# A change to a kernel

A Trainium2 kernel in Tile. Each change is traced through the code before it is run; then its result is given, and at the end why.

## The inputs

From the reference program:

~~~python
D_MODEL = 1024
BATCH = 1
SEQ = 2048
DEPTH = 1
DEC_BATCH = 8
DEC_SEQ = 4
PAST_LEN = 2048
PAGE_SIZE = 128
MIX_W = D_MODEL
M_WIDTH = MIX_W // 2
M_HEADS = 4
M_DV = M_WIDTH // M_HEADS
M_DK = M_DV // 2
QK_W = 2 * M_HEADS * M_DK
CONV_W = 4
CHUNK = 128
A_WIDTH = MIX_W - M_WIDTH
A_HEADS = 8
A_HD = A_WIDTH // A_HEADS
A_KV = 2
A_GROUP = A_HEADS // A_KV
KV_W = A_KV * A_HD
WINDOW = 128
D_FF = 4 * D_MODEL
P_DIM = 256
PROJ_W = QK_W + 2 * M_WIDTH + 2 * M_HEADS + A_WIDTH + 2 * KV_W
EPS = 1e-6
kernel_name = "hymba_mlstm_swa_sink_decode_step"
F32 = jnp.float32
_drawn_inputs = setup_inputs
def setup_inputs(seed: int = 0) -> dict:
    key = jax.random.key(seed)
    ks = jax.random.split(key, 26)
    def nrm(k, shape, s):
        return jax.random.normal(k, shape, F32) * s
    def gain(k, width):
        return 1.0 + 0.1 * jax.random.normal(k, (DEPTH, width), F32)
    b_i = nrm(ks[0], (DEPTH, M_HEADS), 0.1)
    b_f = 3.0 + nrm(ks[1], (DEPTH, M_HEADS), 0.5)
    return {
        'x_prompt': nrm(ks[2], (BATCH, SEQ, D_MODEL), 1.0),
        'x_sample': nrm(ks[3], (DEC_BATCH, DEC_SEQ, D_MODEL), 1.0),
        'p_prompt': nrm(ks[4], (DEPTH, BATCH, SEQ, P_DIM), 1.0),
        'p_sample': nrm(ks[5], (DEPTH, DEC_BATCH, DEC_SEQ, P_DIM), 1.0),
        'state_mlstm_c': nrm(ks[6], (DEPTH, DEC_BATCH, M_HEADS, M_DK, M_DV), 0.5),
        'state_mlstm_n': nrm(ks[7], (DEPTH, DEC_BATCH, M_HEADS, M_DK), 1.0),
        'state_mlstm_m': nrm(ks[8], (DEPTH, DEC_BATCH, M_HEADS), 1.0),
        'state_mlstm_conv': nrm(ks[9], (DEPTH, DEC_BATCH, CONV_W - 1, QK_W), 1.0),
        'cache_swa_k': nrm(ks[10], (DEPTH, DEC_BATCH, WINDOW, A_KV, A_HD), 1.0),
        'cache_swa_v': nrm(ks[11], (DEPTH, DEC_BATCH, WINDOW, A_KV, A_HD), 1.0),
        'norm_mix_pre': gain(ks[12], D_MODEL),
        'w_in': nrm(ks[13], (DEPTH, D_MODEL, PROJ_W), D_MODEL ** -0.5),
        'b_gates': jnp.concatenate([b_i, b_f], axis=-1),
        'conv_w': nrm(ks[14], (DEPTH, CONV_W, QK_W), CONV_W ** -0.5),
        'mlstm_norm': gain(ks[15], M_WIDTH),
        'attn_sinks': nrm(ks[16], (DEPTH, A_HEADS), 1.0),
        'attn_norm': gain(ks[17], A_WIDTH),
        'w_out': nrm(ks[18], (DEPTH, MIX_W, D_MODEL), MIX_W ** -0.5),
        'norm_mix_post': gain(ks[19], D_MODEL),
        'norm_ffn_pre': gain(ks[20], D_MODEL),
        'w_up': nrm(ks[21], (DEPTH, D_MODEL, D_FF), D_MODEL ** -0.5),
        'w_down': nrm(ks[22], (DEPTH, D_FF, D_MODEL), D_FF ** -0.5),
        'norm_ffn_post': gain(ks[23], D_MODEL),
        'w_pgate': nrm(ks[24], (DEPTH, D_MODEL, D_MODEL), D_MODEL ** -0.5),
        'w_pproj': nrm(ks[25], (DEPTH, P_DIM, D_MODEL), P_DIM ** -0.5),
    }
def setup_inputs(seed=0):
    import zlib
    import numpy as np
    out = dict(_drawn_inputs(seed))
    spreads = {}
    factors = {}
    for name, (base, spread) in spreads.items():
        noise = np.random.default_rng([zlib.crc32(name.encode()), seed]).standard_normal(out[name].shape)
        drawn = base * np.exp(spread * noise) if base else spread * noise
        out[name] = __import__('jax').numpy.asarray(drawn.astype(out[name].dtype))
    for name, factor in factors.items():
        out[name] = (out[name] * factor).astype(out[name].dtype)
    return out
~~~

## The kernel

This version passes the check below. Parts that the changes do not touch are left out, as marked.

~~~python
from contextlib import ExitStack
import numpy as np
import concourse.bass as bass
import concourse.tile as tile
from concourse import mybir
from concourse._compat import with_exitstack
F32 = mybir.dt.float32
F32R = mybir.dt.float32r
BF16 = mybir.dt.bfloat16
AF = mybir.ActivationFunctionType
ALU = mybir.AluOpType
PSUM = bass.MemoryType.PSUM
DRAM = bass.MemoryType.DRAM
P = 128
D = 1024
SEQ = 2048
NB = SEQ // P
KT = D // P
DB = 8
DT = 4
NS = DB * DT
MH = 4
MK = 64
MV = 128
AH = 8
AD = 64
WIN = 128
FF = 4096
PD = 256
EPS = 1e-6
BIG = 1e30
O_QK, O_V, O_O, O_G, O_QA, O_KA, O_VA = 0, 512, 1024, 1536, 1544, 2056, 2184
CHUNKS = ((0, 1, 2), (3, 4, 5), (6, 7, 8), (9, 10, 11), (12, 13), (14, 15))
GROUPS = (
# ... lines 35 to 38 left out
CMAX = 3
HS = NS // 2
UW = CMAX * P
WT = 528
FS = 2
QB = 5
SPACE = 6.0
MPACE = 3.0
GBUF = 2
UENG = "d", "d", "ppp", "ppp", "", "p", "pp"
FAST = 4, 2, 2
TSP = 1.4
WBUF = 5
WIDE = 4
DECW = 20.0
DECF = 1.0
UPW = 7.0, 7.0
UPS = 2.8, 3.5
XTW = 2.5, 2.5
XTS = 2.8, 2.8
LBUF = 3
MIXW = 6.0
LODVE = 2
STEPS = FF // (FS * P)
LOOK = 0
LOOKR = 0
def shape_constants():
# ... lines 66 to 82 left out
    kp = np.concatenate([np.tile(np.arange(WIN), DB), WIN + np.tile(np.arange(DT), DB)])
# ... lines 84 to 106 left out
    return np.ascontiguousarray(a, np.float32), np.ascontiguousarray(b, np.float32)
def bc(ap, axis, n):
    v = ap.unsqueeze(axis)
    shape = list(v.shape)
    shape[axis] = n
    return v.broadcast_to(tuple(shape))
class Flow:
    def __init__(self, tc):
        self.tc, self.pe, self.t, self.sides = tc, tc.nc.tensor, 0.0, []
    def issue(self, ins, out, x, passes):
        self.tc.keep_in_program_order(ins)
        n = 1
        for d in list(out.shape)[1:]:
            n *= d
        us = max(0.107, passes * n / 2400.0)
        self.t += us / 2 if out.shape[0] == 64 and passes == 4 else us
    def matmul(self, out, lhsT, rhs, start, stop):
        ins = self.pe.matmul(out, lhsT, rhs, start=start, stop=stop)
        self.issue(ins, out, rhs, 1 if rhs.dtype == F32R else 4)
    def transpose(self, out, src, ident):
        self.issue(self.pe.transpose(out, src, ident), out, src, 2)
    def side(self):
        s = Side()
        self.sides.append(s)
        return s
    def step(self, s):
        while s.gens:
            try:
                s.ready = self.t + next(s.gens[0])
                return
            except StopIteration:
                s.gens.pop(0)
    def tick(self):
        for s in self.sides:
            if s.gens and s.ready <= self.t:
                self.step(s)
    def wait(self, us):
        end = self.t + us
        while self.t < end:
            r = [s.ready for s in self.sides if s.gens]
            t = min(r + [end])
            if t >= end:
                self.t = end
                return
            self.t = max(self.t, t)
            self.tick()
    def drain(self, s):
        while s.gens:
            if s.ready > self.t:
                self.wait(s.ready - self.t)
            self.step(s)
class Side:
    def __init__(self):
        self.gens, self.ready = [], 0.0
    def add(self, gen):
        self.gens.append(gen)
@with_exitstack
def hybrid_layer(ctx: ExitStack, tc: tile.TileContext, A, O):
# ... lines 165 to 181 left out
    const = ctx.enter_context(tc.tile_pool(name="const", bufs=1))
    dram = ctx.enter_context(tc.tile_pool(name="dram", bufs=1, space=DRAM))
    ps_mm = ctx.enter_context(tc.tile_pool(name="ps_mm", bufs=3, space=PSUM))
    ps_s = ctx.enter_context(tc.tile_pool(name="ps_s", bufs=2, space=PSUM))
    ps_m = ctx.enter_context(tc.tile_pool(name="ps_m", bufs=2, space=PSUM))
    ps_o = ctx.enter_context(tc.tile_pool(name="ps_o", bufs=1, space=PSUM))
    def psum(pool_, nm):
        return pool_.tile([P, 512], F32, tag="ps", name=nm)
    def split(hi, lo, src):
        act.copy(hi, src)
        dve.tensor_tensor(lo, src, hi.bitcast(F32), ALU.subtract)
    def split_gain(hi, lo, src, g):
        n = src.shape[2]
        t = jp.tile([P, 4, P], F32, tag="g", name="g" + tname(), bufs=GBUF)[: src.shape[0], : src.shape[1], :n]
        dve.tensor_tensor(t, src, bc(g, 2, n), ALU.mult)
        act.copy(hi, t)
        dve.tensor_tensor(lo, t, hi.bitcast(F32), ALU.subtract)
# ... lines 199 to 201 left out
    def weng():
        nonlocal turns
        turns += 1
        return dve if turns % LODVE == 0 else pool
    def wsplit(hi, lo, src, eng=None):
        act.copy(hi, src)
        (eng or weng()).tensor_tensor(lo, src, hi.bitcast(F32), ALU.subtract)
    class Ring:
        def __init__(self, es, nm, raws, pairs):
            self.nm = nm
            self.raw = es.enter_context(tc.tile_pool(name=nm + "raw", bufs=raws))
            self.pair = es.enter_context(tc.tile_pool(name=nm + "pair", bufs=pairs))
            self.n = 0
            self.plan, self.ready = None, []
        def product(self, i, src):
            if i == 0:
                self.n += 1
                self.blocks = []
                for e in range(2):
                    t = self.wide.tile([P, KT // 2, 2 * P], F32, tag="w", name=f"{self.nm}b{self.n}{e}")
# ... lines 222 to 236 left out
        def block(self, src, eng):
            self.n += 1
            v = []
            for t in "hl":
                t = self.pair.tile([P, WT], F32R, tag=t, name=f"{self.nm}{t}{self.n}")
                v.append(t[:, :512].rearrange("p (k n) -> p k n", k=4))
            wsplit(*v, src, eng)
            return v
        def take(self, n=1):
            while len(self.ready) < n + (LOOK if n > 2 else LOOKR):
                make = next(self.plan, None)
                if make is None:
                    break
                self.ready.append(make())
            out, self.ready = self.ready[:n], self.ready[n:]
            return out
        def tiles(self):
            self.n += 1
            r = self.raw.tile([P, WT], F32, tag="r", name=f"{self.nm}r{self.n}")
            h = self.pair.tile([P, WT], F32R, tag="h", name=f"{self.nm}h{self.n}")
            l = self.pair.tile([P, WT], F32R, tag="l", name=f"{self.nm}l{self.n}")
            return r, h, l
        def row(self, src, n):
            r, h, l = self.tiles()
            dma(r[:, :n], src)
            wsplit(h[:, :n], l[:, :n], r[:, :n])
            return h, l
        def heads(self, src, j, n):
            r, h, l = self.tiles()
            for s in range(2):
                o = s * 256 + j * AD
                dma(r[s * AD : (s + 1) * AD, :n], src[o : o + AD])
            wsplit(h[:, :n], l[:, :n], r[:, :n])
            return h, l
        def multi(self, srcs, kn, n):
            r, h, l = self.tiles()
            v = [t[:, : kn * n].rearrange("p (k n) -> p k n", k=kn) for t in (r, h, l)]
            for off, w, s in srcs:
                dma(v[0][:, :, off : off + w], s)
            wsplit(h[:, : kn * n], l[:, : kn * n], r[:, : kn * n])
            return v[1], v[2]
        def pairs(self, segs):
            r, h, l = self.tiles()
            v = r[:, :512].rearrange("p (k n) -> p k n", k=2)
            for off, src in segs:
                dma(v[:, :, off : off + 128], src)
            rv = r[:, :512].rearrange("p (k s j c) -> p k s j c", k=2, s=2, j=2)
            hv, lv = (t[:, :512].rearrange("p (k j s c) -> p k j s c", k=2, s=2, j=2) for t in (h, l))
            for s in range(2):
                wsplit(hv[:, :, :, s], lv[:, :, :, s], rv[:, :, s])
            return [t[:, :512].rearrange("p (k n) -> p k n", k=2) for t in (h, l)]
    small = ctx.enter_context(tc.tile_pool(name="small", bufs=6))
    ring = Ring(ctx, "w", 5, 7)
    def rows2(k, o, n):
        return w_in[k * P : (k + 2) * P, o : o + n].rearrange("(k p) n -> p k n", p=P)
# ... lines 292 to 337 left out
    tpA = ctx.enter_context(tc.tile_pool(name="tpA", bufs=1))
    jp = ctx.enter_context(tc.tile_pool(name="jp", bufs=1))
    es_proj = ExitStack()
    xpool = es_proj.enter_context(tc.tile_pool(name="xpool", bufs=3))
    xq = {}
    def load_x(src, n, nm):
        x = xpool.tile([P, D], F32, tag="x", name=nm)
        dma(x[:n], src)
        return x
    xq[0] = load_x(xp[0:P, :], P, "x0")
    nca = A["const_a"].shape[1]
    ident = const.tile([P, P], F32, name="ident")
    dma(ident, A["const_a"][:, 0:P])
    nhalf = const.tile([P, 1], F32, name="nhalf")
    pool.memset(nhalf, -0.5)
    ones = const.tile([P, 1], F32, name="ones")
    pool.memset(ones, 1.0)
    rsa = const.tile([P, NB], F32, name="rsa")
    rq = const.tile([P, NB + 1, 2], F32, name="rq")
    prow = const.tile([32, P], F32, name="prow")
    pcol = const.tile([P, 32], F32, name="pcol")
# ... lines 359 to 361 left out
    bi = const.tile([MH, 2], F32, name="bi")
    sink = const.tile([P, AH], F32, name="sink")
# ... lines 364 to 377 left out
    def row_rstd(x, n, dim, tag, nm):
        t = small.tile([P, 3], F32, tag="rs" + tag, name=nm + "t")
        junk = jp.tile([P, D], BF16, tag="j", name=nm + "j", bufs=2)
        act.activation(junk[:n, :dim], x, AF.Square, accum_out=t[:n, 0:1])
        dve.tensor_scalar(t[:n, 1:2], t[:n, 0:1], 1.0 / dim, EPS, ALU.mult, ALU.add)
        pool.tensor_tensor(t[:n, 2:3], t[:n, 1:2], nhalf[:n], ALU.pow)
        return t[:, 2:3]
    class Chunk:
        def __init__(self, pool_, nm):
            self.h, self.l = (
                [pool_.tile([P, KT // 2, UW], F32R, tag=f"{t}{e}", name=f"{nm}{t}{e}") for e in range(2)]
                for t in "hl"
            )
        def at(self, k, c):
            return self.h[k // 4][:, k % 4, c], self.l[k // 4][:, k % 4, c]
        def part(self, e, c):
            return self.h[e][:, :, c], self.l[e][:, :, c]
    def transpose_split(src, hi, lo, pool_, nm, g=None):
        n = src.shape[1] // P
        v = psum(pool_, nm + "t")[:, : n * P].rearrange("p (k t) -> p k t", k=n)
        for i in range(n):
            pe.transpose(v[:, i], src[:, i * P : (i + 1) * P], ident)
        if g is None:
            split(hi, lo, v)
        else:
            split_gain(hi, lo, v, g)
    def transpose_split_s(src, st, nk, pool_, nm, g=None):
        pt = psum(pool_, nm + "t")
        v = pt[:, : nk * NS].rearrange("p (k t) -> p k t", k=nk)
        for i in range(nk):
            pe.transpose(v[:, i], src[:NS, i * P : (i + 1) * P], ident[:NS, :NS])
        parts = st[:, :nk, 0:NS], st[:, :nk, NS : 2 * NS]
        if g is None:
            split(*parts, v)
        else:
            split_gain(*parts, v, g)
    def mm3(ps, a, b, start, stop):
        pe.matmul(ps, a[0], b[0], start=start, stop=False)
        pe.matmul(ps, a[0], b[1], start=False, stop=False)
        pe.matmul(ps, a[1], b[0], start=False, stop=stop)
    def mm2s(ps, st, w, start, stop):
        pe.matmul(ps[:64], st, w[0], start=start, stop=False)
        pe.matmul(ps[:64], st, w[1], start=False, stop=stop)
    def join2(dst, src, tmp):
        act.copy(tmp, src[NS : 2 * NS])
        dve.tensor_tensor(dst, src[:NS], tmp, ALU.add)
    yd = [[dram.tile([P, 512], F32, name=f"yd{b}{e}") for e in range(2)] for b in range(NB)]
    yds = [dram.tile([NS, 512], F32, name=f"yds{e}") for e in range(2)]
    x1d = [dram.tile([P, D], F32, name=f"x1d{b}") for b in range(NB)]
    x1ds = dram.tile([NS, D], F32, name="x1ds")
    es1 = ExitStack()
    keep = es1.enter_context(tc.tile_pool(name="keep", bufs=1, side="right"))
    cst = keep.tile([P, nca - P], F32, name="cst")
# ... lines 431 to 433 left out
    gpre = keep.tile([P, D], F32, name="gpre")
    dma(gpre, A["norm_mix_pre"][0:1, :].broadcast_to((P, D)))
    zsd = dram.tile([NS, 2312], F32, name="zsd")
    Z_V, Z_O, Z_QK, Z_QA, Z_G, Z_KA, Z_VA = 0, 512, 1024, 1536, 2048, 2056, 2184
    hist0 = keep.tile([P, 4, 3], F32, name="hist0")
    pool.memset(hist0, 0.0)
    zero = keep.tile([MH, P], F32, name="zero")
    pool.memset(zero, 0.0)
    pm = es1.enter_context(tc.tile_pool(name="pm", bufs=1, side="right"))
    sm = es1.enter_context(tc.tile_pool(name="sm", bufs=2, side="right"))
    es0 = ExitStack()
    pw = es0.enter_context(tc.tile_pool(name="pw", bufs=1, side="right"))
    sw = es0.enter_context(tc.tile_pool(name="sw", bufs=2, side="right"))
    cv_pool = es_proj.enter_context(tc.tile_pool(name="cv", bufs=2))
    def norm_x(x, n, nm):
        r = row_rstd(x[:n], n, D, "x", nm)
        dve.scalar_tensor_tensor(x[:n], x[:n], r[:n], gpre[:n], ALU.mult, ALU.mult)
    stS = None
    def sample_evac(ps, n, zoff, nm):
        t = cv_pool.tile([NS, 512], F32, tag="se", name=nm + "se", bufs=1)
        join2(t[:, :n], ps[:, :n], t[:, :n])
        dma(zsd[:, zoff : zoff + n], t[:, :n])
    C = None
# ... lines 457 to 459 left out
    def fetch(ci):
        for b in CHUNKS[ci]:
            if b > 0:
                xq[b] = load_x(xp[b * P : (b + 1) * P, :], P, f"x{b}")
                norm_x(xq[b], P, f"x{b}")
        if ci == len(CHUNKS) - 1:
            xq["s"] = load_x(xs, NS, "xs")
            norm_x(xq["s"], NS, "xs")
    chunk = None
    def transpose_x(x, blocks, i, e, pool_):
        hs = slice(e * 512, e * 512 + 512)
        c = slice(i * P, (i + 1) * P)
        transpose_split(xq[blocks[i]][:, hs], *x.part(e, c), pool_, f"x{blocks[i]}{e}")
    def project(ci, blocks):
        nonlocal hist, stS, chunk
        nb = len(blocks)
        W = nb * P
# ... lines 477 to 480 left out
        def samp(w, n, zoff, nm):
            ps = psum(ps_mm, "sp" + nm)
            for k in range(KT):
                mm2s(ps[:, :n], stS[:, k], w(k), k == 0, k == KT - 1)
            sample_evac(ps, n, zoff, nm)
            pe.tick()
        def by2(ts):
            return lambda k: (ts[k // 2][0][:, k % 2], ts[k // 2][1][:, k % 2])
# ... lines 489 to 491 left out
        Kh = pw.tile([P, 2, (CMAX + 1) * P], F32R, tag="Kh", name=f"Kh{ci}", bufs=2)
        Kl = pw.tile([P, 2, (CMAX + 1) * P], F32R, tag="Kl", name=f"Kl{ci}", bufs=2)
# ... lines 494 to 499 left out
        def window_keys(i):
            b = blocks[i]
            kd = pw.tile([P, 2, 2, AD], F32, tag="kd", name=f"kd{b}", bufs=2)
            dve.tensor_copy(kd, bc(r["gv"][i][:, 8:136].rearrange("p (s c) -> p s c", s=2), 2, 2))
            pk = psum(ps_m, f"pk{b}")
            pk3 = pk[:, : 2 * P].rearrange("p (s t) -> p s t", s=2)
            for s in range(2):
                pe.transpose(pk3[:, s], kd[:, s].rearrange("p e c -> p (e c)"), ident)
            split(Kh[:, :, cols(i + 1)], Kl[:, :, cols(i + 1)], pk3)
        def gates_values(i):
            b = blocks[i]
            ps = psum(ps_mm, f"gv{b}")
            for k in range(KT):
                mm3(ps[:, :264], x.at(k, cols(i)), wg(k), k == 0, k == KT - 1)
                pe.tick()
            gv = pw.tile([P, 264], F32, tag="gv", name=f"gvs{b}", bufs=2 * CMAX + 1)
            act.copy(gv, ps[:, :264])
            r["gv"].append(gv)
            pe.tick()
# ... lines 519 to 529 left out
        if sample:
            stS = keep.tile([P, KT, 2 * NS], F32R, name="stS")
# ... lines 532 to 540 left out
        for half in range(2):
            wa = by2(ring.take(4))
            for m in (2 * half, 2 * half + 1):
# ... lines 544 to 551 left out
                t = pw.tile([P, 2, CMAX * P], F32R, tag="qa", name=f"qas{ci}{m}", bufs=QB)
# ... lines 553 to 569 left out
        nh = pm.tile([P, 4, 3], F32, tag="hist", name=f"hist{ci}", bufs=2)
        r["qk"] = []
        for half in range(2):
            wq = by2(ring.take(4))
            for m in (2 * half, 2 * half + 1):
# ... lines 575 to 580 left out
                u = cv_pool.tile([P, 3 + CMAX * P], F32, tag="u", name=f"u{ci}{m}")
# ... lines 582 to 584 left out
                acc = cv_pool.tile([P, CMAX * P], F32, tag="acc", name=f"acc{ci}{m}")
# ... lines 586 to 588 left out
                th = cv_pool.tile([P, CMAX * P], F32, tag="th", name=f"th{ci}{m}", bufs=1)
# ... lines 590 to 594 left out
                t = pm.tile([P, CMAX * P], F32, tag="qk", name=f"qks{ci}{m}", bufs=QB)
# ... lines 596 to 600 left out
        for nm, zoff in (("v", Z_V), ("o", Z_O)):
# ... lines 602 to 623 left out
            for i, b in enumerate(blocks):
                ps = pss[i]
                if nm == "v":
                    t = pm.tile([P, MH, 130], F32, tag="v", name=f"vs{b}", bufs=CMAX)
# ... lines 628 to 630 left out
                else:
                    t = pm.tile([P, 512], F32, tag="o", name=f"os{b}", bufs=CMAX)
# ... lines 633 to 640 left out
    def gate_logs(fx, t1):
        act.activation(t1, fx, AF.Abs)
        act.activation(t1, t1, AF.Exp, scale=-1.0)
        act.activation(t1, t1, AF.Ln, bias=1.0)
        dve.scalar_tensor_tensor(fx, fx, 0.0, t1, ALU.min, ALU.subtract)
    def gates(ci, blocks, r):
        nb = len(blocks)
        W = nb * P
        R = pm.tile([MH, 4, CMAX * P], F32, tag="R", name=f"R{ci}")
# ... lines 650 to 658 left out
    def gate_scans(ci, blocks, r):
        nonlocal mprev
        nb = len(blocks)
        W = nb * P
        R = r["R"]
        lf, bt = R[:, 1], R[:, 3]
        Mt = pm.tile([MH, CMAX * P], F32, tag="Mt", name=f"Mt{ci}")
        mp = pm.tile([MH, CMAX + 1], F32, tag="mp", name=f"mp{ci}", bufs=2)
# ... lines 667 to 685 left out
        mbd = dram.tile([MH, CMAX * P], F32, tag="mbd", name=f"mbd{ci}", bufs=2)
        act.dma_start(mbd[:, :W], Mt[:, :W])
        r["mbd"] = mbd
    def gate_columns(ci, blocks, r):
        nb = len(blocks)
        W = nb * P
        R = r["R"]
        b3 = lambda ap: ap.rearrange("p (n t) -> p n t", t=P)
        pc = psum(ps_m, f"pc{ci}")
        pv = pc[:, : nb * 16].rearrange("p (n q) -> p n q", q=16)
        for i in range(nb):
            for q in range(4):
                pe.transpose(pv[:, i, q * 4 : q * 4 + 4], R[:, q, i * P : (i + 1) * P], ident[:MH, :MH])
        for pr in range(2):
            pe.matmul(
                pc[:, 64 + 4 * pr : 64 + 4 * pr + nb],
                selp[:MH, pr, :],
                b3(R[:, 1, :W])[:, :, P - 1],
                start=True,
                stop=True,
            )
        col = pm.tile([P, 72], F32, tag="col", name=f"col{ci}", bufs=2)
        dve.tensor_copy(col[:, : nb * 16], pc[:, : nb * 16])
        dve.tensor_copy(
            col[:, 64:72].rearrange("p (r n) -> p r n", r=2)[:, :, :nb],
            pc[:, 64:72].rearrange("p (r n) -> p r n", r=2)[:, :, :nb],
        )
        r["col"] = col
    def mlstm_finish(num, e_col, sig, y, n, nm):
        t = small.tile([P, 24], F32, tag="fin", name=nm + "f", bufs=2)
        den = num[:n, :, 128]
        dve.scalar_tensor_tensor(t[:n, 0:4], den, -1.0, den, ALU.mult, ALU.max)
        dve.scalar_tensor_tensor(t[:n, 4:8], e_col, 8.0, t[:n, 0:4], ALU.mult, ALU.max)
        dve.reciprocal(t[:n, 8:12], t[:n, 4:8])
        junk = jp.tile([P, MV], BF16, tag="jm", name=nm + "jm")
        for h in range(MH):
            act.activation(junk[:n], num[:n, h, 0:MV], AF.Square, scale=t[:n, 8 + h : 9 + h], accum_out=t[:n, 12 + h : 13 + h])
        dve.tensor_scalar(t[:n, 16:20], t[:n, 12:16], 1.0 / MV, EPS, ALU.mult, ALU.add)
        pool.tensor_tensor(t[:n, 20:24], t[:n, 16:20], nhalf[:n].broadcast_to((n, 4)), ALU.pow)
        dve.tensor_tensor(t[:n, 20:24], t[:n, 20:24], t[:n, 8:12], ALU.mult)
        for h in range(MH):
            c = slice(h * MV, (h + 1) * MV)
            dve.scalar_tensor_tensor(y[:n, c], num[:n, h, 0:MV], t[:n, 20 + h : 21 + h], sig[:n, c], ALU.mult, ALU.mult)
    def mlstm_chunk(r, blocks):
        nonlocal C
        qk, col = r["qk"], r["col"]
        rows = lambda h: slice((h % 2) * MK, (h % 2) * MK + MK)
        cq = lambda i, q, h: col[:, i * 16 + q * 4 + h : i * 16 + q * 4 + h + 1]
        Ws = {}
        def weights(i):
            Wt = sm.tile([P, MH, P], F32, tag="Wt", name=f"Wt{blocks[i]}")
            dma(Wt, bc(r["mbd"][:, i * P : (i + 1) * P], 0, P))
            dve.tensor_tensor(Wt, Wt, bc(mask, 1, MH), ALU.add)
            for h in range(MH):
                act.activation(Wt[:, h], Wt[:, h], AF.Exp, bias=cq(i, 0, h), scale=-1.0)
            Ws[i] = Wt
        todo = []
        def finish():
            if todo and len(r.get("o", ())) == len(blocks):
                i, num = todo.pop(0)
                y = sm.tile([P, 512], F32, tag="ym", name=f"ym{blocks[i]}")
                mlstm_finish(num, col[:, i * 16 + 8 : i * 16 + 12], r["o"][i], y, P, f"m{blocks[i]}")
                dma(yd[blocks[i]][0], y)
        weights(0)
        yield 3.0
        for i, b in enumerate(blocks):
            c = slice(i * P, (i + 1) * P)
            v = r["v"][i]
            if i + 1 < len(blocks):
                weights(i + 1)
            pK = psum(ps_m, f"mK{b}")
            for p in range(2):
                pe.transpose(pK[:, p * P : (p + 1) * P], qk[2 + p][:, c], ident)
            kw = sm.tile([P, MH, MK], F32, tag="kw", name=f"kw{b}")
            dve.tensor_tensor(
                kw, pK[:, 0:256].rearrange("p (h d) -> p h d", h=MH), bc(col[:, i * 16 + 12 : i * 16 + 16], 2, MK), ALU.mult
            )
            yield MPACE
            pS = [psum(ps_m, f"mS{b}{e}")[:, : 2 * P].rearrange("p (h t) -> p h t", h=2) for e in range(2)]
            for h in range(MH):
                pe.matmul(pS[h % 2][:, h // 2], qk[2 + h // 2][rows(h), c], qk[h // 2][rows(h), c], start=True, stop=True)
            Wt = Ws.pop(i)
            We = Wt.rearrange("p (g e) t -> p e g t", e=2)
            for e in range(2):
                dve.tensor_tensor(We[:, e], pS[e], We[:, e], ALU.mult)
            while len(todo) > 1:
                finish()
                yield 0.5
            num = sm.tile([P, MH, 130], F32, tag="num", name=f"num{b}")
            yield MPACE
            if C is not None:
                pX = [psum(ps_m, f"mX{b}{p}").rearrange("p (h t) -> p h t", h=2) for p in range(2)]
                for h in range(MH):
                    pe.matmul(pX[h % 2][:, h // 2, :130], qk[h // 2][rows(h), c], C[rows(h), h // 2], start=True, stop=True)
                for h in range(MH):
                    dve.tensor_scalar(num[:, h], pX[h % 2][:, h // 2, :130], cq(i, 1, h), None, ALU.mult)
                yield MPACE
            pI = [psum(ps_m, f"mI{b}{p}").rearrange("p (h t) -> p h t", h=2) for p in range(2)]
            for h in range(MH):
                pe.matmul(pI[h // 2][:, h % 2, :130], Wt[:, h], v[:, h], start=True, stop=True)
            for p in range(2):
                n_ = num[:, 2 * p : 2 * p + 2]
                if C is None:
                    act.copy(n_, pI[p][:, :, :130])
                else:
                    dve.tensor_tensor(n_, pI[p][:, :, :130], n_, ALU.add)
            yield MPACE
            pU = psum(ps_m, f"mU{b}").rearrange("p (h t) -> p h t", h=2)
            for h in range(MH):
                pe.matmul(pU[rows(h), h // 2, :130], kw[:, h], v[:, h], start=True, stop=True)
            Cn = sm.tile([P, 2, 130], F32, tag="C", name=f"C{b}")
            for p in range(2):
                if C is None:
                    dve.tensor_copy(Cn[:, p], pU[:, p, :130])
                else:
                    dve.scalar_tensor_tensor(
                        Cn[:, p], C[:, p], col[:, 64 + 4 * p + i : 65 + 4 * p + i], pU[:, p, :130], ALU.mult, ALU.add
                    )
            C = Cn
            todo.append((i, num))
            finish()
            yield MPACE
        while todo:
            finish()
            yield 0.5
    def swa_chunk(r, blocks):
        units = [(i, j) for i in range(len(blocks)) for j in range(4)]
        sinks = sink.rearrange("p (s j) -> p s j", s=2)
        S, T, pos, ts = {}, {}, {}, {}
        start = lambda i: P if blocks[i] == 0 else 0
        def scores(i, j):
            b, lo = blocks[i], start(i)
            if j == 0:
                ts[i] = sw.tile([P, 32], F32, tag="swt", name=f"swt{b}")
            t = ts[i]
            pS = psum(ps_s, f"aS{b}{j}").rearrange("p (s k) -> p s k", s=2)
            ks = slice(i * P + lo, i * P + 2 * P)
            for s in range(2):
                q = r["qa"][j][:, s, i * P : (i + 1) * P]
                pe.matmul(pS[:, s, lo:], q, r["Kh"][:, s, ks], start=True, stop=False)
                pe.matmul(pS[:, s, lo:], q, r["Kl"][:, s, ks], start=False, stop=True)
            s_ = sw.tile([P, 2, 2 * P + 2], F32, tag="s", name=f"s{b}{j}", bufs=3)
            pool.tensor_copy(s_[:, :, 2 * P : 2 * P + 1], sinks[:, :, j : j + 1])
            mx, nm, sm, rd = (t[:, q * 8 + 2 * j : q * 8 + 2 * j + 2] for q in range(4))
            for s in range(2):
                h = 4 * s + j
                dve.tensor_tensor_reduce(
                    s_[:, s, lo : 2 * P], pS[:, s, lo:], bias[:, j, lo:], 1.0 if s == 0 else 0.0625, sink[:, h : h + 1], ALU.add, ALU.max, mx[:, s : s + 1]
                )
            dve.tensor_scalar(nm, mx, -1.0, None, ALU.mult)
            for s in range(2):
                e_ = s_[:, s, lo : 2 * P + 1]
                act.activation(e_, e_, AF.Exp, bias=nm[:, s : s + 1], accum_out=sm[:, s : s + 1])
            dve.reciprocal(rd, sm)
            for s in range(2):
                e_ = s_[:, s, lo : 2 * P]
                dve.tensor_scalar(e_, e_, rd[:, s : s + 1], None, ALU.mult)
            S[i, j] = s_
        def turn(i, j):
            b, k0 = blocks[i], start(i) // P
            s_ = S.pop((i, j))
            pT = psum(ps_s, f"aT{b}{j}").rearrange("p (s k q) -> p s k q", s=2, k=2)
            pt = sw.tile([P, 2, 2, P], F32, tag="pt", name=f"pt{b}{j}")
            for s in range(2):
                for k in range(k0, 2):
                    pe.transpose(pT[:, s, k], s_[:, s, k * P : (k + 1) * P], ident)
            act.copy(pt[:, :, k0:], pT[:, :, k0:])
            T[i, j] = pt
        def values(i, j):
            b, k0 = blocks[i], start(i) // P
            if j == 0:
                pos[i] = psum(ps_o, f"aO{b}").rearrange("p (j q) -> p j q", j=4)
            pO, pt = pos[i], T.pop((i, j))
            for k in range(k0, 2):
                vw = r["gv"][i] if k else prev["va"]
                for s in range(2):
                    vs = slice(136 + s * AD, 136 + (s + 1) * AD)
                    pe.matmul(pO[s * AD : (s + 1) * AD, j], vw[:, vs], pt[:, s, k], start=k == k0, stop=k == 1)
            if j < 3:
                return
            prev["va"] = r["gv"][i]
            y = sw.tile([P, 512], F32, tag="ya", name=f"ya{b}")
            act.copy(y.rearrange("p (j q) -> p j q", j=4), pO)
            dma(yd[b][1], y)
            sq = sw.tile([P, 512], F32, tag="ya", name=f"sq{b}")
            act.activation(sq.rearrange("p (j q) -> p j q", j=4), pO, AF.Square)
            ss = sw.tile([P, P], F32, tag="ss", name=f"ss{b}", bufs=1)
            dve.tensor_reduce(ss, sq.rearrange("p (j q) -> p q j", j=4), mybir.AxisListType.X, ALU.add)
            sums.append((i, ss))
        def rstd(i, ss):
            b, t = blocks[i], ts[i]
            pR = psum(ps_m, f"aR{b}")
            pe.matmul(pR[:, 0:1], ss, ones, start=True, stop=True)
            dve.tensor_scalar(t[:, 0:1], pR[:, 0:1], 1.0 / 512, EPS, ALU.mult, ALU.add)
            pool.tensor_tensor(rsa[:, b : b + 1], t[:, 0:1], nhalf, ALU.pow)
        sums = []
        for n in range(len(units) + 3):
            while sums:
                rstd(*sums.pop())
            if 2 <= n < len(units) + 2:
                values(*units[n - 2])
            if 1 <= n < len(units) + 1:
                turn(*units[n - 1])
            if n < len(units):
                scores(*units[n])
            yield SPACE
    NCB = 808
    def decode_mlstm(sp):
        cb = sp.tile([P, NCB], F32, name="cb")
# ... lines 895 to 900 left out
        zqk = sp.tile([NS, 512], F32, name="zqk")
        dma(zqk, zsd[:, Z_QK : Z_QK + 512])
        zg = sp.tile([NS, 2 * MH], F32, name="zg")
# ... lines 904 to 911 left out
        hrow = sp.tile([DB * 3, 512], F32, name="hrow")
# ... lines 913 to 918 left out
        u = sp.tile([P, 4, DB, 7], F32, name="su")
        dve.tensor_copy(u[:, :, :, 0:3], ph[:, 0:96].rearrange("p (m b j) -> p m b j", m=4, b=DB))
        dve.tensor_copy(u[:, :, :, 3:7], ph[:, 128:256].rearrange("p (m b j) -> p m b j", m=4, b=DB))
        acc = sp.tile([P, 4, DB, DT], F32, name="sacc")
# ... lines 923 to 926 left out
        th = sp.tile([P, 4, DB, DT], F32, name="sth")
        act.activation(th, acc, AF.Tanh)
        qk = sp.tile([P, 4, NS], F32, name="sqk")
        qk4 = qk.rearrange("p m (b t) -> p m b t", b=DB)
        dve.scalar_tensor_tensor(qk4, th, 1.0, acc, ALU.add, ALU.mult)
        pg = psum(ps_s, "dpg")
# ... lines 933 to 935 left out
        mps = sp.tile([MH, DB], F32, name="mps")
        dma(mps, A["state_mlstm_m"].rearrange("l b h -> h (l b)"))
        lf = sp.tile([MH, 2, NS], F32, name="slf")
# ... lines 939 to 944 left out
        R = sp.tile([MH, 5, NS], F32, name="sR")
# ... lines 946 to 949 left out
        mnew = sp.tile([MH, 2, DB], F32, name="mnew")
        dve.tensor_tensor(mnew[:, 0], v3(bt)[:, :, DT - 1], v3(Mt)[:, :, DT - 1], ALU.add)
        dma(O[10].rearrange("l b h -> h (l b)"), mnew[:, 0])
        dve.tensor_tensor(v3(R[:, 1]), bc(mps, 2, DT), v3(Mt), ALU.subtract)
        dve.scalar_tensor_tensor(R[:, 2], bt, -1.0, Mt, ALU.mult, ALU.subtract)
        dve.tensor_tensor(v3(R[:, 3]), v3(R[:, 0]), v3(Mt)[:, :, DT - 1 : DT].broadcast_to((MH, DB, DT)), ALU.subtract)
# ... lines 956 to 963 left out
        col = sp.tile([NS, 16], F32, name="scol")
        dve.tensor_copy(col, pc[:NS, 0:16])
        dec8 = sp.tile([DB, MH], F32, name="dec8")
# ... lines 967 to 971 left out
        dec = sp.tile([P, 16], F32, name="sdec")
# ... lines 973 to 977 left out
        Wt = sp.tile([NS, MH, NS], F32, name="sW")
# ... lines 979 to 981 left out
        rows = lambda h: slice((h % 2) * MK, (h % 2) * MK + MK)
        pS = [psum(ps_s, f"dpS{e}")[:NS, : 2 * NS].rearrange("p (h t) -> p h t", h=2) for e in range(2)]
        for h in range(MH):
            pe.matmul(pS[h % 2][:, h // 2], qk[rows(h), 2 + h // 2], qk[rows(h), h // 2], start=True, stop=True)
        We = Wt.rearrange("p (g e) t -> p e g t", e=2)
# ... lines 987 to 989 left out
        va = sp.tile([NS, MH, 130], F32, name="sva")
# ... lines 991 to 993 left out
        num = sp.tile([NS, MH, 130], F32, name="snum")
# ... lines 995 to 1003 left out
        q2 = sp.tile([NS, MH, 2, MK], F32, name="sq2")
        for e in range(2):
            dve.tensor_copy(q2[:, :, e], pq[:NS, 0:256].rearrange("p (h d) -> p h d", h=MH))
        kw = sp.tile([NS, MH, MK], F32, name="skw")
# ... lines 1008 to 1012 left out
        qm = sp.tile([P, MH, 4, NS], F32, name="sqm")
        for h in range(MH):
            dve.tensor_tensor(qm[:, h], bc(pq2[:, h * NS : (h + 1) * NS], 1, 4), qmask, ALU.mult)
        cs = sp.tile([P, 4, MH, 130], F32, name="scs")
# ... lines 1017 to 1037 left out
        so = sp.tile([NS, 512], F32, name="sso")
# ... lines 1039 to 1041 left out
        y = sp.tile([NS, 512], F32, name="sym")
        mlstm_finish(num, col[:, 8:12], so, y, NS, "dm")
        dma(yds[0], y)
        for h in range(MH):
            km = sp.tile([NS, DB, MK], F32, tag="skm", name=f"skm{h}", bufs=1)
# ... lines 1047 to 1067 left out
    def decode_swa(sp):
        nk = DB * WIN + NS
        bias_s = sp.tile([P, nk], F32, name="bias_s")
        dma(bias_s, A["const_b"][:, NCB : NCB + nk])
        zqa = sp.tile([NS, 512], F32, name="zqa")
        dma(zqa, zsd[:, Z_QA : Z_QA + 512])
        zkv = sp.tile([NS, 256], F32, name="zkv")
        dma(zkv, zsd[:, Z_KA : Z_KA + 256])
        y = sp.tile([NS, 512], F32, name="sya")
        kc = sp.tile([WIN, DB, 128], F32, name="skc")
        vc = sp.tile([WIN, DB, 128], F32, name="svc")
        dma(kc, A["cache_swa_k"].rearrange("l b s k d -> s (l b) (k d)"))
        dma(vc, A["cache_swa_v"].rearrange("l b s k d -> s (l b) (k d)"))
        snk = sp.tile([P, 2], F32, name="ssnk")
# ... lines 1082 to 1090 left out
        qt = sp.tile([AD, 2, P], F32, name="sqt")
# ... lines 1092 to 1094 left out
        for kv in range(2):
            kts = sp.tile([AD, nk], F32, tag="skts", name=f"skts{kv}", bufs=1)
# ... lines 1097 to 1106 left out
            s_ = sp.tile([P, nk], F32, tag="sss", name=f"sss{kv}", bufs=1)
            t = sp.tile([P, 8], F32, tag="sst", name=f"sst{kv}", bufs=2)
# ... lines 1109 to 1128 left out
            pts = sp.tile([P, 9, P], F32, tag="spts", name=f"spts{kv}", bufs=1)
# ... lines 1130 to 1151 left out
    def decode():
        yield DECW
        for dec in (decode_mlstm, decode_swa):
            with tc.tile_pool(name=dec.__name__, bufs=1, side="right", reuse_waits="tile") as sp:
                for us in dec(sp):
                    yield DECF * us
    for ci, blocks in enumerate(CHUNKS):
# ... lines 1159 to 1165 left out
    tpB = es2.enter_context(tc.tile_pool(name="tpB", bufs=1, reuse_waits="tile"))
    fpA = es2.enter_context(tc.tile_pool(name="fpA", bufs=3, reuse_waits="tile"))
    fpB = es2.enter_context(tc.tile_pool(name="fpB", bufs=3, reuse_waits="tile"))
    gp = es2.enter_context(tc.tile_pool(name="gp", bufs=1, reuse_waits="tile"))
    es_lp = ExitStack()
    lp = es_lp.enter_context(tc.tile_pool(name="lp", bufs=LBUF, reuse_waits="tile"))
    def open_lp():
        nonlocal es_lp, lp
        es_lp = ExitStack()
        lp = es_lp.enter_context(tc.tile_pool(name="lp", bufs=LBUF, side="right", reuse_waits="tile"))
    def gain(src, nm):
        g = gp.tile([P, D], F32, tag="g", name=nm)
        dma(g, src[0:1, :].broadcast_to((P, D)))
        return g
    gpost, gffn = gain(A["norm_mix_post"], "gpost0"), None
    def load(src, n, nm):
        t = lp.tile([P, D], F32, tag="ld", name=nm)
        dma(t[:n], src)
        return t
    ms = {}
    def finished(b, half, g, scale):
        n, nm = tok(b)
        if half == 0:
            ms[b] = small.tile([P, 6], F32, tag="ms", name=f"ms{nm}", bufs=8)
        v = f[b][:n, half * 512 : half * 512 + 512]
        junk = jp.tile([P, D], BF16, tag="j", name=f"j{nm}{half}", bufs=2)
        act.activation(junk[:n, :512], v, AF.Square, scale=scale, accum_out=ms[b][:n, half : half + 1])
        eng = (pool, dve)[half]
        eng.tensor_tensor(v, v, g[:n, half * 512 : half * 512 + 512], ALU.mult)
    def residual(b, rs, x):
        n, nm = tok(b)
        for half in range(2):
            hs = slice(half * 512, half * 512 + 512)
            dve.scalar_tensor_tensor(f[b][:n, hs], f[b][:n, hs], rs, x[:n, hs], ALU.mult, ALU.add)
    def rstd(b):
        n, nm = tok(b)
        t = ms[b]
        dve.tensor_scalar(t[:n, 2:3], t[:n, 0:1], t[:n, 1:2], EPS, ALU.add, ALU.add)
        pool.tensor_tensor(t[:n, 3:4], t[:n, 2:3], nhalf[:n], ALU.pow)
        return t[:n, 3:4]
    def tok(b):
        return (NS, "s") if b == "s" else (P, f"{b}")
# ... lines 1208 to 1210 left out
    def chunk_tile(ci, nm):
        return Chunk(tpA if ci == 0 else tpB, nm)
    def join_s(dst, ps, w, nm):
        t = lp.tile([P, D], F32, tag="ld", name=nm + "j")
        join2(dst, ps[:, :w], t[:NS, :w])
    def post_mix(b, src, x1dst):
        n, nm = tok(b)
        i = NB if b == "s" else b
        x = load(src, n, f"xr{nm}")
        residual(b, rstd(b), x)
        dma(x1dst, f[b][:n])
        junk = jp.tile([P, D], BF16, tag="j", name=f"ju{nm}", bufs=2)
        t = ms[b]
        act.activation(junk[:n], f[b][:n], AF.Square, scale=1.0 / 32, accum_out=t[:n, 4:5])
        dve.tensor_scalar(t[:n, 5:6], t[:n, 4:5], EPS, None, ALU.add)
        dve.reciprocal(rq[:n, i, 0:1], t[:n, 5:6])
        dve.tensor_scalar(rq[:n, i, 1:2], rq[:n, i, 0:1], 1.0 / 32, None, ALU.mult)
    def mix_load(gi, ci, c, sample):
        x = yt[ci] = chunk_tile(ci, f"yt{gi}{ci}")
        sample = sample and ci == 0
        if sample:
            yt["s"] = sp2.tile([P, KT, 2 * NS], F32R, tag="s", name="sy2")
        todo = [(i, b, lp.tile([P, D], F32, tag="ld", name=f"y_{b}"), yd[b]) for i, b in enumerate(c)]
        if sample:
            todo.append((None, "s", lp.tile([P, D], F32, tag="ld", name="y_s"), yds))
# ... lines 1236 to 1248 left out
    def mix_mm(gi, ci, c, sample):
        x = yt[ci]
        sample = sample and ci == 0
        for b in c:
            f[b] = (fpA if ci == 0 else fpB).tile([P, D], F32, tag="f", name=f"f{b}")
        if sample:
            f["s"] = fpA.tile([P, D], F32, tag="f", name="fs")
# ... lines 1256 to 1312 left out
    cvo = sm.tile([3, 512], F32, tag="ym", name="cvo")
# ... lines 1314 to 1318 left out
    hp = es2.enter_context(tc.tile_pool(name="hp", bufs=5, reuse_waits="tile"))
    wp = es2.enter_context(tc.tile_pool(name="wp", bufs=WBUF, reuse_waits="tile"))
    sp2 = es2.enter_context(tc.tile_pool(name="sp2", bufs=2, reuse_waits="tile"))
# ... lines 1322 to 1324 left out
    def mlp(gi, chunks, sample):
        nonlocal gffn
        gffn = gain(A["norm_ffn_post"], f"gffn{gi}")
        G = f"{gi}"
        if sample:
            f["t"] = es2.enter_context(tc.tile_pool(name="ft", bufs=1, reuse_waits="tile")).tile(
                [P, KT, len(chunks[1]) * P + NS], F32, name="ft"
            )
        def up(s, ci, wu, hid):
            c = chunks[ci]
            W = len(c) * P + (HS if sample else 0)
            x = ut[ci]
            for ft in range(FS):
# ... lines 1338 to 1344 left out
                t = wp.tile([P, UW], F32, tag="re", name="re" + nm)[:, :W]
                hidden(s, ci, ft, t, ps[:, :W], hid)
                pe.tick()
        def hidden(s, ci, ft, t, src, hid):
            nm, W = f"{G}{s}{ci}{ft}", t.shape[1]
            act.activation(t, src, AF.Relu)
            act.square(t, t)
            hid[ci, ft] = [hp.tile([P, UW], F32R, tag=f"h{e}", name=f"h{e}{nm}") for e in "hl"]
            split(*(y[:, :W] for y in hid[ci, ft]), t)
            if sample and ci == 1:
                for y, z in zip(hid[0, ft], hid[1, ft]):
                    pool.tensor_copy(z[:, W : W + HS], y[:, W - HS : W].bitcast(F32))
        def temp(nm, n):
            return ring.wide.tile([P, KT // 2, 2 * P], F32, tag="w", name=f"{nm}{G}")[:, :, :n]
        def sums():
            nonlocal X
            W = len(chunks[0]) * P + (HS if sample else 0)
            B = [[[y[:, :, :W] for y in ut[ci].part(e, slice(0, W))] for e in range(2)] for ci in range(2)]
            T = [[tp.tile([P, KT // 2, W], F32R, name=f"t{i}{e}{G}") for e in "hl"] for i in range(3)]
# ... lines 1364 to 1388 left out
            X = [*B[0], T[1], B[1][0], T[2], T[0], B[1][1]]
        def last_sum():
            n = X[3][0].shape[2] // 2
            for q in range(2):
                c = slice(q * n, (q + 1) * n)
                b12, b22 = [[y[:, :, c].bitcast(F32) for y in X[i]] for i in (3, 6)]
                h, l = [y[:, :, c] for y in X[3]]
                t, t3 = [temp(f"tl{i}{q}", n) for i in range(2)]
                dve.tensor_tensor(t, b22[0], b12[0], ALU.subtract)
                dve.tensor_tensor(t3, b22[1], b12[1], ALU.subtract)
                dve.tensor_tensor(t3, t3, t, ALU.add)
                act.copy(h, t3)
                dve.tensor_tensor(l, t3, h.bitcast(F32), ALU.subtract)
        def up_both(s, X, hid):
            W = X[0][0].shape[2]
            nm = f"{G}{s}"
            turn = iter(X)
            def product(n):
                ps = psum(ps_s, f"up{nm}{n}")[:, :W]
                w, x = ring.take()[0], next(turn)
                for k in range(4):
                    mm3(ps, [t[:, k] for t in w], [t[:, k] for t in x], k == 0, k == 3)
                    pe.tick()
                return ps
            t = [wp.tile([P, UW], F32, tag="re", name=f"re{nm}{n}")[:, :W] for n in range(4)]
# ... lines 1414 to 1429 left out
            def mm(i, ft):
                if ft == 0:
                    ps[i] = psum(ps_mm, f"dn{G}{s}{names[i]}")[:, : out(i).shape[1]]
                mm3(ps[i], w(i, ft), x(i, ft), ft == 0, ft == FS - 1)
                pe.tick()
# ... lines 1435 to 1446 left out
        def down(s, ci, half, wd, hid):
            c = chunks[ci]
            if sample and ci == 1:
                W = len(c) * P + NS
# ... lines 1451 to 1463 left out
        def down_weights():
            return [[t[:, :512] for t in w] for w in ring.take(FS)]
        X = None
        for s in range(STEPS):
# ... lines 1468 to 1480 left out
            if s == FAST[gi] - 1:
# ... lines 1482 to 1484 left out
                tp = es_t.enter_context(tc.tile_pool(name="tp", bufs=1, side="right", reuse_waits="tile"))
                ring.wide = es_t.enter_context(tc.tile_pool(name="wide", bufs=WIDE, side="right", reuse_waits="tile"))
# ... lines 1487 to 1504 left out
    def post_ffn(b, x1src):
        n, nm = tok(b)
        i = NB if b == "s" else b
        x = load(x1src, n, f"x1_{nm}")
        rs = rstd(b)
        dve.tensor_tensor(rs, rs, rq[:n, i, 0:1], ALU.mult)
        residual(b, rs, x)
    def finish(b, half, pg, pv, n, nm):
        hs = slice(half * 512, half * 512 + 512)
        t = gw.tile([P, 512], F32, tag="sg", name=f"sg{nm}{half}")
        act.activation(t[:n], pg, AF.Tanh, scale=0.5)
        dve.scalar_tensor_tensor(t[:n], t[:n], 1.0, pv, ALU.add, ALU.mult)
        o = gw.tile([P, 512], F32, tag="ot", name=f"ot{nm}{half}")
        dve.scalar_tensor_tensor(o[:n], t[:n], 0.5, f[b][:n, hs], ALU.mult, ALU.add)
        dst = y_s[:, hs] if b == "s" else y_p[b * P : (b + 1) * P, hs]
        dma(dst, o[:n])
    def gate_post(gi, ci, c, sample):
# ... lines 1522 to 1544 left out
        if sample:
            xt["s"] = sp2.tile([P, KT, 2 * NS], F32R, tag="s", name="sx2")
            transpose_split_s(f["s"], xt["s"], KT, ps_m, "xts")
    def gate_embed(gi, ci, c, sample):
        ph = gw.tile([P, 2, CMAX * P], F32R, tag="ph", name=f"ph{gi}{ci}")
        pl = gw.tile([P, 2, CMAX * P], F32R, tag="pl", name=f"pl{gi}{ci}")
        xt["p", ci] = (ph, pl)
        sample = sample and ci == 1
        for i, b in enumerate(c):
            t = gw.tile([P, PD], F32, tag="p", name=f"p{b}")
# ... lines 1555 to 1557 left out
        if sample:
            t = gw.tile([P, PD], F32, tag="p", name="ps")
            dma(t[:NS], ps_in)
            xt["ps"] = gw.tile([P, 2, 2 * NS], F32R, tag="sp", name="sp_", bufs=1)
            transpose_split_s(t, xt["ps"], 2, ps_m, "pts")
    def gate_mm(gi, ci, c, sample, ready):
        banks = (ps_s, ps_s, ps_o)
        sample = sample and ci == 1
        for half in range(2):
# ... lines 1567 to 1569 left out
            def embed():
# ... lines 1571 to 1577 left out
                if sample:
# ... lines 1579 to 1581 left out
                    jv = gw.tile([P, 512], F32, tag="jv", name=f"jv{half}", bufs=1)
# ... lines 1583 to 1604 left out
            if sample:
                jg = gw.tile([P, 512], F32, tag="jg", name=f"jg{half}", bufs=1)
                join_s(jg[:NS], pgS, 512, f"jg{half}")
                finish("s", half, jg[:NS], jv[:NS], NS, "s")
    for gi, chunks in enumerate(GROUPS):
# ... lines 1610 to 1621 left out
        for ci in mlp(gi, chunks, sample):
            if ci == 0:
                es_gw = ExitStack()
                gw = es_gw.enter_context(tc.tile_pool(name="gw", bufs=2, reuse_waits="tile"))
                tsp.add(gate_embed(*part[0]))
                tsp.add(gate_post(*part[0]))
        def first_ready():
            pe.drain(tsp)
            tsp.add(gate_embed(*part[1]))
            tsp.add(gate_post(*part[1]))
# ... lines 1632 to 1639 left out
_INS = [
# ... lines 1641 to 1645 left out
_OUTS = [
# ... lines 1647 to 1650 left out
def kernel(**inputs):
# ... lines 1652 to 1658 left out
    for name, a in named.items():
        arrays[f"in_{name}_dram"] = a
        ins[name] = nc.dram_tensor(f"in_{name}_dram", a.shape, mybir.dt.from_np(a.dtype), kind="ExternalInput").ap()
    outs = [
        nc.dram_tensor(f"out_{i}_dram", shape, F32, kind="ExternalOutput").ap() for i, shape in enumerate(_OUTS)
# ... lines 1664 to 1669 left out
~~~

## The check

Each version is built for the chip and then run in the instruction-level simulator with its race detector on. The run must end, and the outputs must be finite and agree with the reference within bounds. A version can fail by a data race, a semaphore race, a deadlock, NaN or inf, wrong values, a read of memory that it has not written, or a refusal by the build. The simulator fills memory that was never written with NaN and refuses most reads of bytes that still belong to an earlier tile. Tile gives a tile its slot at its first write; tiles of one tag take their slots in the order in which the code first writes them, while other ready work may be reordered; a deadlock over slots is found when the kernel is built.

## Change 1, to the kernel above

~~~diff
--- before.py
+++ after.py
@@ -450,7 +450,7 @@
         dve.scalar_tensor_tensor(x[:n], x[:n], r[:n], gpre[:n], ALU.mult, ALU.mult)
     stS = None
     def sample_evac(ps, n, zoff, nm):
-        t = cv_pool.tile([NS, 512], F32, tag="se", name=nm + "se", bufs=1)
+        t = jp.tile([P, 4, P], F32, tag="g", name=nm + "se", bufs=GBUF).rearrange("p k n -> p (k n)")[:NS]
         join2(t[:, :n], ps[:, :n], t[:, :n])
         dma(zsd[:, zoff : zoff + n], t[:, :n])
     C = None
@@ -746,8 +746,18 @@
                 y = sm.tile([P, 512], F32, tag="ym", name=f"ym{blocks[i]}")
                 mlstm_finish(num, col[:, i * 16 + 8 : i * 16 + 12], r["o"][i], y, P, f"m{blocks[i]}")
                 dma(yd[blocks[i]][0], y)
+        def scores(i):
+            c = slice(i * P, (i + 1) * P)
+            pS = [psum(ps_m, f"mS{blocks[i]}{e}")[:, : 2 * P].rearrange("p (h t) -> p h t", h=2) for e in range(2)]
+            for h in range(MH):
+                pe.matmul(pS[h % 2][:, h // 2], qk[2 + h // 2][rows(h), c], qk[h // 2][rows(h), c], start=True, stop=True)
+            We = Ws[i].rearrange("p (g e) t -> p e g t", e=2)
+            for e in range(2):
+                dve.tensor_tensor(We[:, e], pS[e], We[:, e], ALU.mult)
         weights(0)
         yield 3.0
+        scores(0)
+        yield MPACE
         for i, b in enumerate(blocks):
             c = slice(i * P, (i + 1) * P)
             v = r["v"][i]
@@ -761,13 +771,9 @@
                 kw, pK[:, 0:256].rearrange("p (h d) -> p h d", h=MH), bc(col[:, i * 16 + 12 : i * 16 + 16], 2, MK), ALU.mult
             )
             yield MPACE
-            pS = [psum(ps_m, f"mS{b}{e}")[:, : 2 * P].rearrange("p (h t) -> p h t", h=2) for e in range(2)]
-            for h in range(MH):
-                pe.matmul(pS[h % 2][:, h // 2], qk[2 + h // 2][rows(h), c], qk[h // 2][rows(h), c], start=True, stop=True)
+            if i + 1 < len(blocks):
+                scores(i + 1)
             Wt = Ws.pop(i)
-            We = Wt.rearrange("p (g e) t -> p e g t", e=2)
-            for e in range(2):
-                dve.tensor_tensor(We[:, e], pS[e], We[:, e], ALU.mult)
             while len(todo) > 1:
                 finish()
                 yield 0.5
@@ -777,8 +783,9 @@
                 pX = [psum(ps_m, f"mX{b}{p}").rearrange("p (h t) -> p h t", h=2) for p in range(2)]
                 for h in range(MH):
                     pe.matmul(pX[h % 2][:, h // 2, :130], qk[h // 2][rows(h), c], C[rows(h), h // 2], start=True, stop=True)
-                for h in range(MH):
-                    dve.tensor_scalar(num[:, h], pX[h % 2][:, h // 2, :130], cq(i, 1, h), None, ALU.mult)
+                for e in range(2):
+                    w = col[:, i * 16 + 4 + e : i * 16 + 8 : 2]
+                    dve.tensor_tensor(num[:, e::2], pX[e][:, :, :130], bc(w, 2, 130), ALU.mult)
                 yield MPACE
             pI = [psum(ps_m, f"mI{b}{p}").rearrange("p (h t) -> p h t", h=2) for p in range(2)]
             for h in range(MH):
@@ -824,7 +831,7 @@
                 q = r["qa"][j][:, s, i * P : (i + 1) * P]
                 pe.matmul(pS[:, s, lo:], q, r["Kh"][:, s, ks], start=True, stop=False)
                 pe.matmul(pS[:, s, lo:], q, r["Kl"][:, s, ks], start=False, stop=True)
-            s_ = sw.tile([P, 2, 2 * P + 2], F32, tag="s", name=f"s{b}{j}", bufs=3)
+            s_ = sw.tile([P, 2, 2 * P + 2], F32, tag="s", name=f"s{b}{j}", bufs=4)
             pool.tensor_copy(s_[:, :, 2 * P : 2 * P + 1], sinks[:, :, j : j + 1])
             mx, nm, sm, rd = (t[:, q * 8 + 2 * j : q * 8 + 2 * j + 2] for q in range(4))
             for s in range(2):
@@ -879,13 +886,13 @@
             dve.tensor_scalar(t[:, 0:1], pR[:, 0:1], 1.0 / 512, EPS, ALU.mult, ALU.add)
             pool.tensor_tensor(rsa[:, b : b + 1], t[:, 0:1], nhalf, ALU.pow)
         sums = []
-        for n in range(len(units) + 3):
-            while sums:
-                rstd(*sums.pop())
+        for n in range(len(units) + 4):
+            if len(sums) > 1 or n == len(units) + 3:
+                rstd(*sums.pop(0))
+            if 3 <= n < len(units) + 3:
+                values(*units[n - 3])
             if 2 <= n < len(units) + 2:
-                values(*units[n - 2])
-            if 1 <= n < len(units) + 1:
-                turn(*units[n - 1])
+                turn(*units[n - 2])
             if n < len(units):
                 scores(*units[n])
             yield SPACE
~~~

### Trace

**Step 1. The hunks.**
- H1: `sample_evac` takes `t` from `jp`, tag `g`, `[P,4,P]`, bufs `GBUF`=2, viewed flat and cut to 32 partitions. It was tag `se` of `cv_pool`.
- H2: `mlstm_chunk` gains a local `scores(i)`, called for block 0 after `weights(0)`, with one more yield. It uses two `ps_m` tiles and `Ws[i]`.
- H3: the loop calls `scores(i + 1)` where block i's scores stood.
- H4: the four `tensor_scalar` calls on `pX` become two `tensor_tensor` calls with a strided column of `col`.
- H5: the tag `s` of `sw` goes from 3 to 4 slots.
- H6: the `swa_chunk` loop runs to `len(units) + 4`. `values` lags by 3, `turn` by 2, and `rstd` pops from the front under an `if`.

**Step 2. H1, shape, lifetime and engines.**
The tile has 4·128 = 512 columns, so `t[:, :n]` with n up to 512 fits, and `[:NS]` gives partitions 0–31. `join2` copies PSUM partitions 32–63 into `t` on ScalarE. VectorE then adds PSUM 0–31 and `t` in place, with one PSUM input and one SBUF input. The DMA out is the last reader. `split_gain` uses the same shape under tag `g` and finishes with its tile in one call, so no holder keeps both slots open across later code. Every byte of `t[:, :n]` is written by `act.copy` before it is read. This closes.

**Step 3. H2 and H3, does each score read finished data?**
For i=0, `scores(0)` follows `weights(0)`, which fills `Ws[0]` with the exponentials. It reads `qk[0..3]`. The old code read `qk[2 + p]` at this same resumption for `pK`, and the `qk` entries are made in order of m, so 0 and 1 exist as well.
In trip 0, `weights(1)` comes first, then `pK`, `kw`, a yield, `scores(1)`, and `Wt = Ws.pop(0)`. `Ws[0]` was already multiplied in place. In trip 1, `weights(2)` needs a third `Wt` on two slots. Wt0's last reader is the `pI` matmul of trip 0, issued earlier. In the last trip the guard `i + 1 < len(blocks)` skips the call. Each block is scored once.

**Step 4. H2, `ps_m` with two slots.**
`scores` opens two tiles and both are read by the two VectorE multiplies before the function returns. `pK` follows on a freed slot, and no `ps_m` tile of this generator stays unread over a yield. Heads 0 and 2 go to `pS[0]`, heads 1 and 3 to `pS[1]`. The view `"p (g e) t -> p e g t"` makes `We[:, e]` heads e and e+2. That matches.

**Step 5. H4, the indices.**
For e=0 the slice is columns i·16+4 and i·16+6; for e=1 it is i·16+5 and i·16+7. `cq(i, 1, h)` is i·16+4+h, so these are heads e and e+2. `pX[e][:, :, :130]` is `[128,2,130]` with `h//2` in its middle axis, `num[:, e::2]` is heads e, e+2, and `bc(w, 2, 130)` is `[128,2,130]`. VectorE has one tensor input from PSUM here, which the Trainium skill's page on PSUM allows. The values are the same products.

**Step 6. H5 and H6, the slots of `s` and `pt`.**
At step n the code runs values(n-3), turn(n-2), scores(n). `S` holds units n-2 and n-1 on entry, turn releases n-2, and scores adds n. Four slots are more than enough. `pt` of n-3 is read by values before turn(n-2) makes another, so two slots serve. `pO` opens at j=0 and is read at j=3, before the next block's j=0. These are sound.

**Step 7. H6, which steps now hold `rstd`?**
`values(i, 3)` is unit 4i+3, so it runs at n = 4i+6 and appends `(i, ss)`. Take chunk 0, blocks (0,1,2), `len(units)` = 12, n = 0..15.
- n=6: append block 0, length 1.
- n=7, 8, 9, 10: `len(sums) > 1` is false at the top, so no `rstd`.
- n=10: append block 1, length 2.
- n=11: `rstd(0)`.
- n=14: append block 2, length 2.
- n=15: `rstd(1)`, and the loop ends.

**Step 8. Who still holds `ts[0]` when block 2 asks for a slot?**
`ts[i] = sw.tile([P, 32], F32, tag="swt", ...)` gives no bufs of its own, so it takes the pool's: `sw` was opened with `bufs=2`. Block 0 takes one slot at n=0, block 1 the other at n=4. Block 2's tile is first written at n=8 by the `tensor_tensor_reduce` whose accumulator output is `mx`, columns of `ts[2]`. That write needs the slot of `ts[0]`.
The accesses of `ts[0]` include `dve.tensor_scalar(t[:, 0:1], pR[:, 0:1], ...)` and the Pool `pow` in `rstd(0)`, now at n=11. In the old loop `rstd(0)` ran at n=6, ahead of n=8. The release therefore waits for code that comes after the request.

**Step 9. Could reordering let `rstd(0)` go first?**
Its `tensor_scalar` needs `pe.matmul(pR[:, 0:1], ss, ones, ...)`. Every matmul and transpose passes through `Flow.issue`, which calls `keep_in_program_order(ins)`. Before n=11 the TensorE order holds `turn(2, 0)` at n=10. Its transposes read `s_` of unit (2,0), columns 0–255. Those columns come from the blocked `tensor_tensor_reduce`, through Exp (whose bias `nm` is also in `ts[2]`) and the scaling by `rd`.
The ring is: write of `ts[2]` → release of `ts[0]` → `rstd(0)` → `pR` matmul → transposes of `turn(2, 0)` → `s_` of (2,0) → write of `ts[2]`. Every edge is in printed code, and the two-slot tag cannot break it. Extra slots of `s` play no part.

**Step 10. `ss`, with `bufs=1`.**
ss1's first write at n=10 needs ss0's reader, the `pR` matmul at n=11. What precedes that matmul on TensorE at n=10 is `turn(2, 0)` and the matmuls of `scores(2, 2)`. The latter need the `ps_s` slot of aS(2,1), freed by VectorE work of n=9, ahead of ss1's write. Taken alone, this late release makes no ring.

**Step 11. Are all sums used?**
No. By step 7, `(2, ss)` stays in `sums`. In a two-block chunk `len(units)` is 8: block 0 is appended at n=6, block 1 at n=10, and n=11 pops only block 0. So the last block of every chunk leaves its `rsa[:, b]` unwritten here. The consumer of `rsa` lies in left-out lines. This second fault would appear only if the kernel were built and run.

**Step 12. Added yields.**
The extra yields shift how the side generators interleave with projection. The places where they are added and drained are left out, so nothing is concluded from them.

**Step 13. Weighing.**
The mLSTM rewrite and the evacuation buffer hold up. The delayed `rstd` makes a cyclic wait over the two `swt` slots in the first three-block chunk, on every schedule that keeps TensorE order. It should be met while the kernel is built, ahead of the missing `rsa` columns. The forecast is a deadlock.

Verdict before the run: it deadlocks (chance of passing: 2 in 100).

### Result

The version deadlocked.

~~~text
DeadlockException: Deadlock detected!
Tile u12_2229 (needed by I-2230, InstTensorCopy from kernel.py::582) is waiting for a slot of tag 'u' of pool 'cv' (bufs=2); all of that tag's slots are held by u10_2113, u11_2166.
Tile swt2_1361 (needed by I-1369, InstCustomDveAnt from kernel.py::839) is waiting for a slot of tag 'swt' of pool 'sw' (bufs=2); all of that tag's slots are held by swt0_648, swt1_992.
Tile wh44_1732 (needed by I-1736, InstTensorCopy from kernel.py::207) is waiting for a slot of tag 'h' of pool 'wpair' (bufs=7); all of that tag's slots are held by wh37_1424, wh38_1431, wh39_1438, wh40_1445, wh41_1705, wh42_1714, wh43_1723.
Tile s30_2082 (needed by I-2083, InstTensorCopy from kernel.py::835) is waiting for a slot of tag 's' of pool 'sw' (bufs=4); all of that tag's slots are held by s20_1367, s21_1494, s22_1577, s23_1682.
Tile wr49_2048 (needed by I-2051, InstDMACopy from kernel.py::275) is waiting for a slot of tag 'r' of pool 'wraw' (bufs=5); all of that tag's slots are held by wr44_1731, wr45_1919, wr46_1928, wr47_1937, wr48_1946.
Tile x9_3987 (needed by I-3988, InstDMACopy from kernel.py::345) is waiting for a slot of tag 'x' of pool 'xpool' (bufs=3); all of that tag's slots are held by x6_2535, x7_2543, x8_2551.
Tile ss1_1563 (needed by I-1564, InstTensorReduce from kernel.py::880) is waiting for a slot of tag 'ss' of pool 'sw' (bufs=1); all of that tag's slots are held by ss0_1184.
If the tiles on a line above must be live at the same time, raise bufs= for their tag or give some of them another tag.
  line 1672, in kernel: with tile.TileContext(nc) as tc:
~~~

## Trying a fix

Steps 8 and 9 found it: `swt2_1361` waits while `swt0_648` and `swt1_992` hold both slots, and `ss1_1563` waits on `ss0_1184`. A repair must issue `rstd(0)` before n=8. Emptying `sums` each step does that without more slots and also cures step 11.

~~~diff
--- before.py
+++ after.py
@@ -888,5 +888,5 @@
         sums = []
         for n in range(len(units) + 4):
-            if len(sums) > 1 or n == len(units) + 3:
+            while sums:
                 rstd(*sums.pop(0))
             if 3 <= n < len(units) + 3:
~~~

Block i is appended at n=4i+6, so its `rstd` runs at n=4i+7, before the tile of block i+2 is first written at n=4i+8. The last block is appended at len(units)+2 and served at len(units)+3, the final trip. Tag `ss` is free again before its next write. The longer generators could still meet a slot limit in left-out drain code, and the fourth slot of `s` takes space; both risks look small. Chance of passing: 83 in 100.

The patched version passed the check.

The run confirms that no cyclic slot wait remains and that outputs agree; the patched version was not run on a chip. The patch cures the fault and gives up only the longer delay of `rstd`; the other hunks passed together, none alone. The cause's "must issue `rstd(0)` before n=8" is too strong: the top of n=8 also precedes `scores(2, 0)`, and by step 9's edges any place ahead of the transposes of `turn(2, 0)` on TensorE avoids this ring, since ready work of the other engines may be reordered. A third `swt` slot would also break this ring, but leave step 11's fault.

## Why change 1 failed

The deciding rule is Tile's: a slot is released only after its tile's last access, here one that `keep_in_program_order` sets behind work needing that slot. It comes from the code; the message confirms the slot wait but names neither `rstd(0)` nor the TensorE order. In the first passing kernel, `while sums` and a lag of 2 put `rstd(0)` at n=6, two trips ahead of the request.

On a chip. The build stops while the instructions are being ordered, so no program exists and nothing reaches a chip.

The trace in hindsight. Steps 7 to 9 decided the case, and their recount holds. The message also lists tag `s` with all four slots held, but the holders are the tiles of block 2, which wait behind the ring; so step 6's count and step 9's remark on `s` stand. Step 10 left `values(1, 3)` out of the TensorE work at n=10; its matmuls do not wait for ss1, so that step's conclusion stands.

The second fault, step 11's unpopped last block, was not reached in the failing version, because the build stopped first. The patched version does not have it: a three-block chunk appends block 2 at n=14, and `while sums:` drains it at n=15. The mLSTM hunks and the evacuation buffer stand unchanged in the patched version. Step 12 rested on left-out lines and concluded nothing; the added yields passed along with the rest.

To carry over. When a pipelined loop delays a tile's last access, write down the trip of that access and the trip in which the tile that comes `bufs` places later in the tag is first written. Then check whether an engine kept in program order puts work that needs the later tile ahead of that access, and whether the changed drain condition still empties the list.
